# Last output-projection block: accumulation banks, completion signals, tail row means, and a shared inverse-root helper

A Trainium2 kernel in raw Bass, reviewed for correctness before it was run.

## The reference

~~~python
import jax, jax.numpy as jnp
from jax import lax
import numpy as np
D_MODEL = 2048
BATCH = 1
SEQ = 256
DEPTH = 2
N_MIXERS = 2
N_HEADS = 16
HEAD_DIM = D_MODEL // N_HEADS
ATTN_WIDTH = N_HEADS * HEAD_DIM
MOBA_BLOCK = 256
MOBA_TOPK = 3
Q_CHUNK = 8
ROPE_THETA = 10000.0
CONV_WIDTH = D_MODEL
CONV_K = 31
RMS_EPS = 1e-6
LN_EPS = 1e-5
NEG = -1e30
N_ATTN_LAYERS = (DEPTH + 1) // 2
N_CONV_LAYERS = DEPTH // 2
kernel_name = "hybrid_moba_conformer_sandwich"
def rms_norm(x, g):
    xf = x.astype(jnp.float32)
    y = xf * lax.rsqrt(jnp.mean(xf * xf, axis=-1, keepdims=True) + RMS_EPS)
    return (y * g.astype(jnp.float32)).astype(x.dtype)
def layer_norm(x, g, b):
    xf = x.astype(jnp.float32)
    mu = jnp.mean(xf, axis=-1, keepdims=True)
    var = jnp.mean(jnp.square(xf - mu), axis=-1, keepdims=True)
    y = (xf - mu) * lax.rsqrt(var + LN_EPS)
    return (y * g.astype(jnp.float32) + b.astype(jnp.float32)).astype(x.dtype)
def apply_rope(t):
    s, d = t.shape[2], t.shape[3]
    half = d // 2
    inv_freq = 1.0 / (ROPE_THETA ** (jnp.arange(half, dtype=jnp.float32) * 2.0 / d))
    ang = jnp.arange(s, dtype=jnp.float32)[:, None] * inv_freq[None, :]
    cos, sin = jnp.cos(ang), jnp.sin(ang)
    tf = t.astype(jnp.float32)
    t1, t2 = tf[..., :half], tf[..., half:]
    return jnp.concatenate([t1 * cos - t2 * sin, t2 * cos + t1 * sin], axis=-1).astype(t.dtype)
def moba_attention(q, k, v):
    b, h, s, d = q.shape
    nb = -(-s // MOBA_BLOCK)
    pad = nb * MOBA_BLOCK - s
    kp = jnp.pad(k, ((0, 0), (0, 0), (0, pad), (0, 0)))
    vp = jnp.pad(v, ((0, 0), (0, 0), (0, pad), (0, 0)))
    k_blk = kp.reshape(b, h, nb, MOBA_BLOCK, d)
    v_blk = vp.reshape(b, h, nb, MOBA_BLOCK, d)
    k_mean = jnp.mean(k_blk.astype(jnp.float32), axis=3)
    scale = d ** -0.5
    q_blk = jnp.arange(s) // MOBA_BLOCK
    gate = jnp.einsum('bhsd,bhnd->bhsn', q.astype(jnp.float32), k_mean)
    past = jnp.arange(nb)[None, :] < q_blk[:, None]
    gate = jnp.where(past, gate, NEG)
    kk = min(MOBA_TOPK, nb)
    _, sel = lax.top_k(gate, kk)
    sel_valid = sel < q_blk[:, None]
    b_idx = jnp.arange(b)[:, None, None, None]
    h_idx = jnp.arange(h)[None, :, None, None]
    n_chunks = s // Q_CHUNK
    def chunk(c):
        start = c * Q_CHUNK
        qc = lax.dynamic_slice_in_dim(q, start, Q_CHUNK, axis=2)
        selc = lax.dynamic_slice_in_dim(sel, start, Q_CHUNK, axis=2)
        validc = lax.dynamic_slice_in_dim(sel_valid, start, Q_CHUNK, axis=2)
        j = start // MOBA_BLOCK
        k_own = lax.dynamic_index_in_dim(k_blk, j, axis=2, keepdims=False)
        v_own = lax.dynamic_index_in_dim(v_blk, j, axis=2, keepdims=False)
        k_sel = k_blk[b_idx, h_idx, selc]
        v_sel = v_blk[b_idx, h_idx, selc]
        s_own = jnp.einsum('bhqd,bhkd->bhqk', qc, k_own).astype(jnp.float32) * scale
        s_sel = jnp.einsum('bhqd,bhqnkd->bhqnk', qc, k_sel).astype(jnp.float32) * scale
        qpos = start + jnp.arange(Q_CHUNK)
        kpos = j * MOBA_BLOCK + jnp.arange(MOBA_BLOCK)
        s_own = jnp.where(kpos[None, :] <= qpos[:, None], s_own, NEG)
        s_sel = jnp.where(validc[..., None], s_sel, NEG)
        scores = jnp.concatenate(
            [s_own, s_sel.reshape(b, h, Q_CHUNK, kk * MOBA_BLOCK)], axis=-1)
        p = jax.nn.softmax(scores, axis=-1).astype(v.dtype)
        p_own = p[..., :MOBA_BLOCK]
        p_sel = p[..., MOBA_BLOCK:].reshape(b, h, Q_CHUNK, kk, MOBA_BLOCK)
        return (jnp.einsum('bhqk,bhkd->bhqd', p_own, v_own)
                + jnp.einsum('bhqnk,bhqnkd->bhqd', p_sel, v_sel))
    outs = lax.map(chunk, jnp.arange(n_chunks))
    return outs.transpose(1, 2, 0, 3, 4).reshape(b, h, s, d)
def moba_mixer(hn, w_in, w_out):
    b, s, _ = hn.shape
    proj = hn @ w_in
    q, k, v, z = jnp.split(proj, 4, axis=-1)
    to_heads = lambda t: t.reshape(b, s, N_HEADS, HEAD_DIM).transpose(0, 2, 1, 3)
    q, k, v = apply_rope(to_heads(q)), apply_rope(to_heads(k)), to_heads(v)
    o = moba_attention(q, k, v).transpose(0, 2, 1, 3).reshape(b, s, ATTN_WIDTH)
    return (o * jax.nn.silu(z)) @ w_out
def conformer_mixer(hn, w_in, b_in, w_dw, b_dw, ln_g, ln_b, w_out, b_out):
    proj = hn @ w_in
    ab = proj[..., :2 * CONV_WIDTH] + b_in
    z = proj[..., 2 * CONV_WIDTH:]
    a, g = jnp.split(ab, 2, axis=-1)
    u = a * jax.nn.sigmoid(g)
    u = lax.conv_general_dilated(
        u, w_dw[:, None, :].astype(u.dtype), window_strides=(1,),
        padding=((CONV_K - 1, 0),), dimension_numbers=('NWC', 'WIO', 'NWC'),
        feature_group_count=CONV_WIDTH) + b_dw
    u = jax.nn.silu(layer_norm(u, ln_g, ln_b))
    return (u * jax.nn.silu(z)) @ w_out + b_out
def setup_inputs(seed: int = 0) -> dict:
    key = jax.random.key(seed)
    ks = jax.random.split(key, 16)
    f32 = jnp.float32
    nrm = lambda k, shape, scale: jax.random.normal(k, shape, f32) * scale
    return {
        "x": nrm(ks[0], (BATCH, SEQ, D_MODEL), 1.0),
        "pre_norm_g": 1.0 + nrm(ks[1], (DEPTH, D_MODEL), 0.05),
        "post_norm_g": 1.0 + nrm(ks[2], (DEPTH, D_MODEL), 0.05),
        "attn_w_in": nrm(ks[3], (N_ATTN_LAYERS, D_MODEL, 4 * ATTN_WIDTH), D_MODEL ** -0.5),
        "attn_w_out": nrm(ks[4], (N_ATTN_LAYERS, ATTN_WIDTH, D_MODEL), ATTN_WIDTH ** -0.5),
        "conv_w_in": nrm(ks[5], (N_CONV_LAYERS, D_MODEL, 3 * CONV_WIDTH), D_MODEL ** -0.5),
        "conv_b_in": nrm(ks[6], (N_CONV_LAYERS, 2 * CONV_WIDTH), 0.02),
        "conv_w_dw": nrm(ks[7], (N_CONV_LAYERS, CONV_K, CONV_WIDTH), CONV_K ** -0.5),
        "conv_b_dw": nrm(ks[8], (N_CONV_LAYERS, CONV_WIDTH), 0.02),
        "conv_ln_g": 1.0 + nrm(ks[9], (N_CONV_LAYERS, CONV_WIDTH), 0.05),
        "conv_ln_b": nrm(ks[10], (N_CONV_LAYERS, CONV_WIDTH), 0.02),
        "conv_w_out": nrm(ks[11], (N_CONV_LAYERS, CONV_WIDTH, D_MODEL), CONV_WIDTH ** -0.5),
        "conv_b_out": nrm(ks[12], (N_CONV_LAYERS, D_MODEL), 0.02),
    }
def reference(x, pre_norm_g, post_norm_g, attn_w_in, attn_w_out, conv_w_in, conv_b_in,
              conv_w_dw, conv_b_dw, conv_ln_g, conv_ln_b, conv_w_out, conv_b_out):
    for i in range(DEPTH):
        hn = rms_norm(x, pre_norm_g[i])
        li = i // N_MIXERS
        if i % N_MIXERS == 0:
            y = moba_mixer(hn, attn_w_in[li], attn_w_out[li])
        else:
            y = conformer_mixer(hn, conv_w_in[li], conv_b_in[li], conv_w_dw[li], conv_b_dw[li],
                                conv_ln_g[li], conv_ln_b[li], conv_w_out[li], conv_b_out[li])
        x = x + rms_norm(y, post_norm_g[i])
    return x
_drawn_inputs = setup_inputs
def setup_inputs(seed=0):
    import zlib
    import numpy as np
    out = dict(_drawn_inputs(seed))
    spreads = {}
    factors = {'conv_b_in': 4.332, 'conv_ln_b': 4.847}
    for name, (base, spread) in spreads.items():
        noise = np.random.default_rng([zlib.crc32(name.encode()), seed]).standard_normal(out[name].shape)
        drawn = base * np.exp(spread * noise) if base else spread * noise
        out[name] = __import__('jax').numpy.asarray(drawn.astype(out[name].dtype))
    for name, factor in factors.items():
        out[name] = (out[name] * factor).astype(out[name].dtype)
    return out
~~~

## The kernel before

This version failed with a data race:

~~~text
PsumBankConflict: PSUM bank conflict (core 0): DVE READ(acc) and the earlier PE WRITE(acc) both use PSUM bank 3, partitions 0-31, and nothing orders them: the earlier instruction is PE instruction #3969 and engine DVE is only synchronized with PE instructions through #3965. Two engines may not access one 2048-byte PSUM bank within the same 32-partition quadrant at the same time, reads included and whether or not their bytes overlap (here partitions 0-127 on PE and 0-127 on DVE): the bank is one single-ported RAM per partition and the hardware does not arbitrate. On trn2 the NEFF runs to completion and NRT reports TRAINIUM_NC_ERROR_TYPE_PSUM_COLLISION (NRT_EXEC_COMPLETED_WITH_ERR, code 1004), a colliding read can return corrupted data and a colliding Activation or DVE write is mostly dropped; measured for every pairing of a PE write, an Activation read or write and a DVE read or write in one block, clean across quadrants and across banks. Order the two with a semaphore wait, or put them on different banks. (neuron-cc's scheduler fences such pairs, in a pass concourse does not run; Tile serializes the accesses to each PSUM bank.)
Prior Instruction I-3638 :  PE Matmult out=[dt.float32@acc_set+1792:[[2048, 128], [1, 256]]] in=[dt.float32r@w_hi_50_set+768:[[4096, 128], [1, 256]], dt.float32r@vT_hi_76_set+2432:[[4096, 128], [1, 128]]] start_tensor_calc=False stop_tensor_calc=False tile_size=(128, 128) tile_position=(0, 0) 
[cut]
~~~

Parts that the change does not touch are left out, as marked.

~~~python
import numpy as np
from contextlib import ExitStack
import concourse.bass as bass
from concourse import mybir
P = 128
SEQ = 256
D = 2048
MT = SEQ // P
KT = D // P
NCOL = 512
SL_K = 2
SLICES = KT // SL_K
RING = 4
LOADS = 4
G = 4
NG = D // NCOL
HALF = 64
TAPS = 31
PAD = TAPS - 1
UW = PAD + SEQ
SCALE = float(P) ** -0.5
RMS_EPS = 1e-6
LN_EPS = 1e-5
S_QKVZ = 0
S_OUT0 = S_QKVZ + 4 * NG * SLICES
S_AG = S_OUT0 + NG * SLICES
S_Z = S_AG + 2 * NG * SLICES
S_OUT1 = S_Z + NG * SLICES
V_PRE0, V_PRE1, V_BA, V_BG, V_BDW, V_LNG, V_LNB = range(0, 7 * KT, KT)
NPRE = 2 * KT
NVEC = 5 * KT
ROOT_AT = 30
FINAL_AT = (28, 30)
ROWS_AT = (7, 9, 11, 26)
LEAD = 2
SPLIT_AFTER = ((0,), (1,), (2,), (3,), (4, 5), (6,), (7, 8), (9,))
SQUARES_AFTER = (1, 2, 3, 5)
STAGED = (4, 1)
OUT_PARTS = ([slice(c, c + NCOL) for c in range(0, D, NCOL)],
             [slice(0, 768), slice(768, 1408), slice(1408, 1792), slice(1792, D)])
HALVES = (slice(0, NCOL // 2), slice(NCOL // 2, NCOL))
DW_ROWS = TAPS * KT // 4
def build(nc, x, pre_g, post_g, w_in0, w_out0, w_in1, b_in, w_dw, b_dw, ln_g, ln_b, w_out1, b_out,
          rope_cos, rope_sin, identity, causal, out):
    f32, f32r = mybir.dt.float32, mybir.dt.float32r
    ALU, ACT, AX = mybir.AluOpType, mybir.ActivationFunctionType, mybir.AxisListType
    ctx = ExitStack()
    with ctx:
        def sem(name):
            return ctx.enter_context(nc.semaphore(name))
        arena = ctx.enter_context(nc.sbuf_tensor("arena", [P, 207 * 256], f32))
        KB = 1024
# ... lines 53 to 65 left out
        A = 80 * KB
# ... lines 67 to 69 left out
        B = 112 * KB
# ... lines 71 to 93 left out
        C = 176 * KB
# ... lines 95 to 130 left out
        acc = ctx.enter_context(nc.psum_tensor("acc", [P, 2, MT, NCOL], f32))
        X = [ctx.enter_context(nc.psum_tensor(f"X{i}", [P, NCOL], f32)) for i in range(4)]
# ... lines 133 to 200 left out
        def cols(w):
            return w.rearrange("(t p) n -> p t n", p=P)
        def rounds(first, it, per, s):
            return it * (per // RING) + (first + s) // RING + 1
        def loaded(first, it, per, s):
# ... lines 206 to 212 left out
        def _(sp):
            def load(first, it, per, j, w, col):
                u = first // 2 + j
                slot = u % LOADS
                if first or not isinstance(it, int) or it or j >= LOADS:
                    for i in (0, 1):
                        sp.wait_ge(lo_ready[(2 * u + i) % RING],
                                   rounds(first - 2 * LOADS, it, per, 2 * j + i))
                kg = j % 4
# ... lines 222 to 227 left out
            wv = cols(w_in0[0])
            def half_load(n, half, done):
                k = 2 * SL_K * n + SL_K * half
                sp.dma_start(raw[:, n, half * SL_K:(half + 1) * SL_K], wv[:, k:k + SL_K, 0:NCOL]).then_inc(done, 16)
            half_load(0, 0, half_in[0])
            c = slice(SEQ, NCOL)
# ... lines 234 to 256 left out
            for j in range(16):
                load(S_OUT0, 0, 32, j, w_out0[0], (j // 4) * NCOL)
                if j == 3:
                    sp.wait_ge(w_used[RING - 1], rounds(S_OUT0, 0, 0, -1))
                    sp.dma_start(gpost0[:], post_g[0:1].to_broadcast([P, D])).then_inc(gpost0_in, 16)
            with sp.Fori(0, NG) as i:
                for j in range(8):
                    u = S_AG // 2 + j
                    for r in (0, 1):
                        sp.wait_ge(lo_ready[(2 * u + r) % RING], rounds(S_AG - 2 * LOADS, i, 16, 2 * j + r))
                    kg = j % 4
                    for e in (0, 1):
# ... lines 269 to 275 left out
            for j in range(16):
                load(S_OUT1, 0, 32, j, w_out1[0], (j // 4) * NCOL)
                if j == 5:
                    sp.wait_ge(fT_done, NG)
                    sp.dma_start(gpost1[:], post_g[1:2].to_broadcast([P, D])).then_inc(bcast1_in, 16)
                    sp.dma_start(bout[:], b_out[0:1].to_broadcast([P, D])).then_inc(bcast1_in, 16)
            ov = out.rearrange("b (m p) n -> p (b m) n", p=P)
            n = 0
# ... lines 284 to 290 left out
        def _(pe):
            def slice_products(first, it, per, s, hi, lo, by_row=False):
                slot = s % RING
                par = ((first + s) // SLICES) % 2
                pe.wait_ge(lo_ready[slot], rounds(first, it, per, s))
                order = [(i, m) for i in range(SL_K) for m in range(MT)]
                if by_row:
                    order.sort(key=lambda im: im[1])
                for n, (i, m) in enumerate(order):
# ... lines 300 to 306 left out
                    if by_row and n == SL_K - 1:
                        last.then_inc(row0_done, 1)
                last.then_inc(w_used[slot], 1)
            def pair_T(rows, bank, tile):
                for i in range(2):
                    for m in range(MT):
# ... lines 313 to 315 left out
            def acc_free(b):
# ... lines 317 to 321 left out
                if o >= 32:
                    pe.wait_ge(y_ready, MT * (o - 31))
            def input_T(layer, h):
                if layer == 0:
# ... lines 326 to 336 left out
            def staged_products(layer, first, h):
# ... lines 338 to 344 left out
                for p, (xs, ws, needs) in enumerate(passes):
                    for which, count in needs:
                        pe.wait_ge(which, count)
                    for i in range(SL_K):
                        k = SL_K * h + i
                        for m in range(MT):
                            last = nc.tensor.matmul(acc[:, first // SLICES % 2, m], xs[:, k, m * P:(m + 1) * P],
                                                    ws[:, slot, i], start=(k == 0 and p == 0), stop=False)
                last.then_inc(w_used[slot], 1)
            def first_block(layer, first, per):
                for h in range(SLICES):
# ... lines 356 to 369 left out
            pe.wait_ge(pre_in, 16)
            nc.tensor.transpose(X[3][:, 0:NPRE], pre_rows[:], ident[0:NPRE, 0:NPRE]).then_inc(vec_T, 1)
            keep_clock(5)
            input_T(0, 1)
# ... lines 374 to 402 left out
            def group(g, first):
                for s in range(SLICES if first else 0, 4 * SLICES):
                    if s % SLICES == 0 and not (first and s < 2 * SLICES):
                        pe.wait_ge(rows_out, 4 * g + s // SLICES - 1)
                    slice_products(S_QKVZ, g, 32, s, xT_hi, xT_lo)
                    if s == 3 and not first:
                        gated_T(g - 1)
                    if s == 9 and first:
                        pe.wait_ge(vec_in, 16 * 4)
                        nc.tensor.transpose(X[1][:, 0:NVEC], vec_rows[:], ident[0:NVEC, 0:NVEC])
                        pe.wait_ge(dw_in, 16)
                        for q in range(4):
                            last = nc.tensor.transpose(X[0][:, q * DW_ROWS:(q + 1) * DW_ROWS], dw_rows[:, q, :],
                                                       ident[0:DW_ROWS, 0:DW_ROWS])
                        last.then_inc(vec_T, 1)
# ... lines 418 to 444 left out
            with pe.Fori(1, NG) as g:
                group(g, False)
            for s in range(4 * SLICES):
                if s % SLICES == 0:
                    acc_free(16 + s // SLICES)
                if s % 2 == 0 and s < SLICES:
                    pe.wait_ge(ulo_ready, s // 2 + 1)
                slice_products(S_OUT0, 0, 0, s, uT_hi, uT_lo, by_row=(s == 4 * SLICES - 1))
# ... lines 453 to 467 left out
            def two_blocks(i, first):
                for s in range(SLICES if first else 0, 2 * SLICES):
                    if s % SLICES == 0:
                        if first:
                            acc_free(20 + s // SLICES)
                        else:
                            pe.wait_ge(rows_out, 20 + 2 * i + s // SLICES - 1)
                    slice_products(S_AG, i, 16, s, xT_hi, xT_lo)
                    if s == 1 and not first:
                        conv_input_pair(2 * i - 1, 1, False)
                    if s == 9:
                        conv_input_pair(2 * i, 0, first)
            two_blocks(0, True)
            with pe.Fori(1, NG) as i:
                two_blocks(i, False)
            def conv_rows(j):
                pe.wait_ge(conv_done, G * (j + 1))
                if j:
                    pe.wait_ge(c_ready, MT * j)
                else:
                    pe.wait_ge(sig_ready, 2 * NG)
                for m in range(MT):
                    for c in range(G):
                        last = nc.tensor.transpose(X[3 - 3 * m][:, c * P:(c + 1) * P],
                                                   cT[:, G * j + c, m * P:(m + 1) * P], ident[:])
                    last.then_inc(cR_done, 1)
            def final_T(n):
                pe.wait_ge(norm_ready, n + 1)
                pe.wait_ge(rows_out, 28 + n + 1)
                if n:
                    pe.wait_ge(silu_ready, n)
                    pe.wait_ge(t_ready, n)
                for b in range(2):
                    pair_T(c_row, X[b], 4 * n + 2 * b)
                    last = pair_T(z_row1, X[2 + b], 4 * n + 2 * b)
                last.then_inc(fT_done, 1)
            for s in range(4 * SLICES):
                if s % SLICES == 0:
                    acc_free(28 + s // SLICES)
                slice_products(S_Z, 0, 0, s, xT_hi, xT_lo)
                if s == 1:
                    conv_input_pair(2 * NG - 1, 1, False)
                if s in ROWS_AT:
                    conv_rows(ROWS_AT.index(s))
                if s in FINAL_AT:
                    final_T(FINAL_AT.index(s))
            for s in range(4 * SLICES):
                if s % SLICES == 0:
                    acc_free(32 + s // SLICES)
                if s < SLICES and s % 2 == 0:
                    pe.wait_ge(vlo_ready, s // 2 + 1)
                if s < 4 * SLICES - RING:
                    slice_products(S_OUT1, 0, 0, s, vT_hi, vT_lo)
                if s in (0, 2):
                    final_T(2 + s // 2)
            def last_products(m, c):
                for s in range(4 * SLICES - RING, 4 * SLICES):
                    slot = s % RING
                    pe.wait_ge(lo_ready[slot], rounds(S_OUT1, 0, 0, s))
                    for i in range(SL_K):
                        k = SL_K * (s % SLICES) + i
                        rows = slice(m * P, (m + 1) * P)
                        a = acc[:, 1, m, c]
                        nc.tensor.matmul(a, vT_hi[:, k, rows], w_hi[:, slot, i, c], start=False, stop=False)
                        nc.tensor.matmul(a, vT_hi[:, k, rows], w_lo[:, slot, i, c], start=False, stop=False)
                        last = nc.tensor.matmul(a, vT_lo[:, k, rows], w_hi[:, slot, i, c], start=False,
                                                stop=(k == KT - 1 and c.stop == NCOL))
                return last
            last_products(0, slice(0, NCOL)).then_inc(row0_done, 1)
            for c in HALVES:
                last_products(1, c).then_inc(half_done, 1)
        @block.scalar
        def _(act):
            def high(first, it, per, s):
                u = first // 2 + s // 2
                slot = s % RING
                if isinstance(it, int) and first + it == 0 and s in (0, 2):
                    act.wait_ge(half_in[s // 2], 16)
                else:
                    act.wait_ge(raw_ready[u % LOADS], loaded(first, it, per, s))
                if first or not isinstance(it, int) or it or s >= RING:
                    act.wait_ge(w_used[slot], rounds(first - RING, it, per, s))
                half = s % 2
                nc.scalar.activation(w_hi[:, slot], raw[:, u % LOADS, 2 * half:2 * half + 2], ACT.Copy
                                     ).then_inc(hi_ready[slot], 1)
            def block_rows(first, it, per, s, dst, scale, func=ACT.Copy):
                act.wait_ge(w_used[RING - 1], rounds(first, it, per, s))
                par = ((first + s) // SLICES) % 2
                for m in range(MT):
                    last = nc.scalar.activation(dst[:, m], acc[:, par, m], func, scale=scale[:, m:m + 1])
                last.then_inc(rows_out, 1)
            def input_high(layer, n, vcol):
                act.wait_ge(xT_done, SLICES * layer + n + 1)
                for c in range(2):
                    t = 2 * n + c
                    last = nc.scalar.activation(
                        xT_hi[:, t], X[n % 4][:, c * SEQ:(c + 1) * SEQ], ACT.Copy,
                        scale=vec[:, vcol + t:vcol + t + 1])
                last.then_inc(xhi_ready, 1)
            def squares(junk, row, m, n, before):
                if before:
                    act.wait_ge(ssq_ready, before)
                nc.scalar.activation(junk, row, ACT.Square, accum_out=ssq[:, m, n:n + 1]).then_inc(ssq_ready, 1)
            act.dma_start(pre_rows[:], pre_g.rearrange("l (t c) -> (l t) c", c=P)).then_inc(pre_in, 16)
            act.wait_ge(vec_T, 1)
            nc.scalar.activation(vec[:, 0:NPRE], X[3][:, 0:NPRE], ACT.Copy).then_inc(vec_ready, 1)
            act.wait_ge(vec_ready, 1)
            def input_squares(junk, n, m, before):
                squares(junk, xrow[:, m, n * NCOL:(n + 1) * NCOL], m, n, before)
            act.wait_ge(x0_in, 16)
            for h in range(SLICES):
                input_high(0, h, V_PRE0)
                for s in SPLIT_AFTER[h]:
# ... lines 581 to 593 left out
            def group_end(s, g):
                if s == 3:
                    if not (isinstance(g, int) and g == 0):
                        act.wait_ge(u_ready, g)
                    block_rows(S_QKVZ, g, 32, 31, z_row, rms[0], ACT.Silu)
                if s == 7:
                    heads_high(g)
            def exponentials(g, h, first):
                if h == 0 and not first:
                    act.wait_ge(pT_done, G * g)
                act.wait_ge(negmax_ready, G * g + h + 1)
                for m in range(MT):
                    c = slice(0, P) if m == 0 else slice(P, 3 * P)
                    last = nc.scalar.activation(probs[:, h, c], X[h][:, c], ACT.Exp, bias=neg_max[:, h, m:m + 1],
                                                scale=SCALE, accum_out=row_sum[:, h, m:m + 1])
                last.then_inc(p_ready, 1)
            def group(g, first):
                for s in range(SLICES + LEAD if first else 0, 4 * SLICES):
                    high(S_QKVZ, g, 32, s)
                    if not first:
                        group_end(s, g - 1)
                    if s == 12 and first:
                        act.wait_ge(vec_T, 2)
                        nc.scalar.activation(vec[:, NPRE:NPRE + NVEC], X[1][:, 0:NVEC], ACT.Copy)
                        nc.scalar.activation(taps[:], X[0][:, 0:TAPS * KT], ACT.Copy).then_inc(vec_ready, 1)
                    if s == 11:
                        if first:
                            act.wait_ge(rms_ready, 1)
                        block_rows(S_QKVZ, g, 32, 7, q_row, rms[0])
                    if s == 18:
                        act.wait_ge(qT_done, g + 1)
# ... lines 625 to 627 left out
                    if s == 19:
                        block_rows(S_QKVZ, g, 32, 15, k_row, rms[0])
                    if s == 24:
                        act.wait_ge(kT_done, g + 1)
# ... lines 632 to 634 left out
                    if s == 27:
                        if not first:
                            act.wait_ge(pv_done, g)
                        block_rows(S_QKVZ, g, 32, 23, v_row, rms[0])
                    if s in (26, 27, 28, 29):
                        exponentials(g, s - 26, first)
            group(0, True)
            with act.Fori(1, NG) as g:
                group(g, False)
            def out0_squares(n):
                for m in range(MT):
                    if n == NG - 1 and m == 0:
                        act.wait_ge(row0_done, 1)
                    else:
                        act.wait_ge(w_used[RING - 1], rounds(S_OUT0, 0, 0, 8 * n + 7))
                    squares(junk1[:], acc[:, n % 2, m], m, n, 8 + MT * n + m)
                act.wait_ge(ssq_ready, 8 + MT * (n + 1))
                act.sem_inc(rows_out, 1)
            for s in range(4 * SLICES):
# ... lines 654 to 681 left out
            def two_blocks(i, first):
                for s in range(SLICES + LEAD if first else 0, 2 * SLICES):
# ... lines 684 to 688 left out
                    if s == 11:
                        if first:
                            act.wait_ge(rms_ready, 3)
                        block_rows(S_AG, i, 16, 7, ag_row[:, 0], rms[2])
                    if s == 13:
# ... lines 694 to 724 left out
            def final_high(n):
                act.wait_ge(t_ready, n + 1)
                nc.scalar.activation(vT_hi[:, 4 * n:4 * n + 4], t_buf[:], ACT.Copy).then_inc(vhi_ready, 1)
            def out1_squares(n):
                for m in range(MT):
                    act.wait_ge(y_ready, MT * n + m + 1)
                    squares(junk1[:], y1[:, m, n * NCOL:(n + 1) * NCOL], m, n, 24 + MT * n + m)
            for s in range(4 * SLICES):
# ... lines 733 to 741 left out
            last_col = (NG - 1) * NCOL
            act.wait_ge(y_ready, MT * (NG - 1) + 1)
            squares(junk1[:], y1[:, 0, last_col:D], 0, NG - 1, 30)
            for j in range(2):
                act.wait_ge(y_ready, MT * (NG - 1) + 2 + j)
                act.wait_ge(ssq_ready, 31 + j)
                c = slice(last_col + HALVES[j].start, last_col + HALVES[j].stop)
                nc.scalar.activation(junk1[:, 0:NCOL // 2], y1[:, 1, c], ACT.Square, accum_out=ssq_half[:, j:j + 1]
                                     ).then_inc(ssq_ready, 1)
        @block.vector
        def _(dve):
            def low(first, it, per, s):
                u = first // 2 + s // 2
                slot = s % RING
                half = s % 2
                dve.wait_ge(hi_ready[slot], rounds(first, it, per, s))
                nc.vector.tensor_tensor(w_lo[:, slot], raw[:, u % LOADS, 2 * half:2 * half + 2], rd(w_hi, slot),
                                        ALU.subtract).then_inc(lo_ready[slot], 1)
            def input_low(layer, n, vcol):
                dve.wait_ge(xhi_ready, SLICES * layer + n + 1)
# ... lines 762 to 768 left out
            def mean_square(first):
                nc.vector.tensor_scalar(mean_sq, first, 1.0 / D, RMS_EPS, ALU.mult, ALU.add).then_inc(ms_ready, 1)
            def mean_of_parts(ready, count):
                dve.wait_ge(ssq_ready, ready)
                nc.vector.reduce_sum(mean_sum, ssq, AX.X).then_inc(sum_ready, 1)
                dve.wait_ge(sum_ready, count)
                mean_square(mean_sum)
            for h in range(SLICES):
# ... lines 777 to 832 left out
            def out0_rows(n, ms=(0, 1)):
                if n == 0:
                    dve.wait_ge(gpost0_in, 16)
                for m in ms:
                    dve.wait_ge(ssq_ready, 8 + MT * n + m + 1)
                    c = slice(n * NCOL, (n + 1) * NCOL)
                    last = nc.vector.tensor_tensor(y0[:, m, c], acc[:, n % 2, m], gpost0[:, c], ALU.mult)
                    if m == 1:
                        last.then_inc(acc_read, 1)
            for s in range(4 * SLICES):
                low(S_OUT0, 0, 0, s)
                group_end(s, NG - 1)
                if s % SLICES == 3 and s > SLICES:
                    out0_rows(s // SLICES - 1)
            def mean_but_last(ready, count):
                dve.wait_ge(ssq_ready, ready)
                nc.vector.reduce_sum(mean_sum, ssq[:, :, 0:NG - 1], AX.X).then_inc(sum_ready, 1)
                dve.wait_ge(sum_ready, count)
                nc.vector.tensor_scalar(mean_part, mean_sum, 1.0 / D, RMS_EPS, ALU.mult, ALU.add
                                        ).then_inc(part_ready, 1)
            def mean_with_last(ready, part):
                dve.wait_ge(ssq_ready, ready)
                dve.wait_ge(part_ready, part)
                nc.vector.scalar_tensor_tensor(out=mean_sq, in0=ssq[:, :, NG - 1], scalar=1.0 / D, in1=mean_part,
                                               op0=ALU.mult, op1=ALU.add).then_inc(ms_ready, 1)
            mean_but_last(14, 2)
            out0_rows(NG - 1, (0,))
            def residual(c, r, y, done):
                for m in range(MT):
                    last = nc.vector.scalar_tensor_tensor(
                        out=xrow[:, m, c], in0=y[:, m, c], scalar=rms[r][:, m:m + 1], in1=xrow[:, m, c],
                        op0=ALU.mult, op1=ALU.add)
                last.then_inc(done, 1)
            mean_with_last(16, 1)
            out0_rows(NG - 1, (1,))
            dve.wait_ge(rms_ready, 2)
            dve.wait_ge(acc_read, NG)
            residual(slice(0, SEQ), 1, y0, x1_ready)
            for h in range(SLICES):
                if h + 1 < SLICES:
                    residual(slice((h + 1) * SEQ, (h + 2) * SEQ), 1, y0, x1_ready)
                input_low(1, h, V_PRE1)
            dve.wait_ge(x1_ready, SLICES)
# ... lines 876 to 878 left out
            def conv_tap(tile, c, k, steps):
                part = X[2][:, c * SEQ:(c + 1) * SEQ]
                last = k == TAPS - 1
                u = u_pad[:, bass.ds(tile, 1), k:k + SEQ]
                out_ = cT[:, bass.ds(tile, 1)] if last else part
                if k == 0:
                    ins = nc.vector.tensor_scalar(part, u, taps[:, bass.ds(tile, 1)],
                                                  vec[:, bass.ds(tile + V_BDW, 1)], ALU.mult, ALU.add)
                else:
                    dve.wait_ge(conv_step, steps)
                    ins = nc.vector.scalar_tensor_tensor(
                        out=out_, in0=u, scalar=taps[:, bass.ds(tile + k * KT, 1)], in1=part,
                        op0=ALU.mult, op1=ALU.add)
                ins.then_inc(conv_done if last else conv_step, 1)
            per_pair = 2 * (TAPS - 1)
            with dve.Fori(0, SLICES) as h:
                dve.wait_ge(sig_ready, h + 1)
                pair = u_pad[:, bass.ds(h * 2, 2), PAD:UW]
                nc.vector.tensor_tensor(pair, pair, sig[:, bass.ds(h % 2, 1)].rearrange(
                    "p b c r -> p (b c) r"), ALU.mult).then_inc(gated, 1)
                dve.wait_ge(gated, h + 1)
                for k in range(TAPS):
# ... lines 901 to 907 left out
            for m in range(MT):
                nc.vector.bn_aggr(mv[:, m], bn[:, m]).then_inc(mv_ready, 1)
            dve.wait_ge(mv_ready, MT)
            nc.vector.tensor_scalar(var_eps, mv[:, :, 1], LN_EPS, None, ALU.add).then_inc(var_ready, 1)
            dve.wait_ge(rstd_ready, 1)
            for n in range(NG):
                for m in range(MT):
                    c = c_row[:, m, n * NCOL:(n + 1) * NCOL]
                    last = nc.vector.tensor_scalar(c, c, mv[:, m, 0:1], rstd[:, m:m + 1], ALU.subtract, ALU.mult)
                last.then_inc(norm_ready, 1)
            for n in range(NG):
                dve.wait_ge(silu_ready, n + 1)
                for b in range(2):
                    part = t_buf[:, 2 * b:2 * b + 2]
                    last = nc.vector.tensor_tensor(part, part, X[2 + b][:].rearrange("p (t r) -> p t r", t=2), ALU.mult)
                last.then_inc(t_ready, 1)
                dve.wait_ge(vhi_ready, n + 1)
                nc.vector.tensor_tensor(vT_lo[:, 4 * n:4 * n + 4], t_buf[:], vT_hi[:, 4 * n:4 * n + 4].bitcast(f32),
                                        ALU.subtract).then_inc(vlo_ready, 1)
            def out1_biased(n, m):
                if n == NG - 1:
                    dve.wait_ge(row0_done, 2)
                else:
                    dve.wait_ge(w_used[RING - 1], rounds(S_OUT1, 0, 0, 8 * n + 7))
                if n == 0:
                    dve.wait_ge(bcast1_in, 32)
                c = slice(n * NCOL, (n + 1) * NCOL)
                nc.vector.tensor_tensor(y1[:, m, c], acc[:, n % 2, m], bout[:, c], ALU.add).then_inc(y_ready, 1)
            def out1_gained(n, m):
                dve.wait_ge(y_ready, MT * n + m + 1)
                c = slice(n * NCOL, (n + 1) * NCOL)
                nc.vector.tensor_tensor(yg1[:, m, c], y1[:, m, c], gpost1[:, c], ALU.mult).then_inc(yg_ready, 1)
            for s in range(SLICES, 4 * SLICES):
                low(S_OUT1, 0, 0, s)
                if s % SLICES == 3:
                    for m in range(MT):
                        out1_biased(s // SLICES - 1, m)
                    for m in range(MT):
                        out1_gained(s // SLICES - 1, m)
            mean_but_last(30, 4)
            out1_biased(NG - 1, 0)
            out1_gained(NG - 1, 0)
            def last_biased(j):
                dve.wait_ge(half_done, j + 1)
                h = HALVES[j]
                c = slice((NG - 1) * NCOL + h.start, (NG - 1) * NCOL + h.stop)
                nc.vector.tensor_tensor(y1[:, 1, c], acc[:, 1, 1, h], bout[:, c], ALU.add).then_inc(y_ready, 1)
            def last_gained(j):
                dve.wait_ge(y_ready, MT * (NG - 1) + 2 + j)
                h = HALVES[j]
                c = slice((NG - 1) * NCOL + h.start, (NG - 1) * NCOL + h.stop)
                nc.vector.tensor_tensor(yg1[:, 1, c], y1[:, 1, c], gpost1[:, c], ALU.mult).then_inc(yg_ready, 1)
            def last_residual(m, c):
                nc.vector.scalar_tensor_tensor(
                    out=xrow[:, m, c], in0=yg1[:, m, c], scalar=rms[3][:, m:m + 1], in1=xrow[:, m, c],
                    op0=ALU.mult, op1=ALU.add).then_inc(o_ready, 1)
            dve.wait_ge(ssq_ready, 31)
            dve.wait_ge(part_ready, 2)
            nc.vector.scalar_tensor_tensor(out=mean_sq[:, 0:1], in0=ssq[:, 0, NG - 1:NG], scalar=1.0 / D,
                                           in1=mean_part[:, 0:1], op0=ALU.mult, op1=ALU.add).then_inc(ms_ready, 1)
            last_biased(0)
            last_gained(0)
            dve.wait_ge(rms_ready, 4)
            dve.wait_ge(yg_ready, MT * (NG - 1) + 1)
            for c in OUT_PARTS[0][0:3]:
                last_residual(0, c)
            dve.wait_ge(ssq_ready, 32)
            nc.vector.scalar_tensor_tensor(out=part_half, in0=ssq_half[:, 0:1], scalar=1.0 / D,
                                           in1=mean_part[:, 1:2], op0=ALU.mult, op1=ALU.add).then_inc(half_part, 1)
            last_biased(1)
            last_residual(0, OUT_PARTS[0][3])
            last_gained(1)
            dve.wait_ge(ssq_ready, 33)
            dve.wait_ge(half_part, 1)
            nc.vector.scalar_tensor_tensor(out=mean_sq[:, 1:2], in0=ssq_half[:, 1:2], scalar=1.0 / D,
                                           in1=part_half, op0=ALU.mult, op1=ALU.add).then_inc(ms_ready, 1)
            dve.wait_ge(rms_ready, 5)
            dve.wait_ge(yg_ready, MT * NG + 1)
            for c in OUT_PARTS[1]:
                last_residual(1, c)
        @block.gpsimd
        def _(pool):
            nc.gpsimd.memset(idle[:], 0.0).then_inc(const_set, 1)
            nc.gpsimd.memset(m_half, -0.5).then_inc(const_set, 1)
            pool.wait_ge(const_set, 2)
            def inverse_root(out_, in_, ready, count, done):
                pool.wait_ge(ready, count)
                nc.gpsimd.tensor_tensor(out_, in_, m_half, ALU.pow).then_inc(done, 1)
            inverse_root(rms[0], mean_sq, ms_ready, 1, rms_ready)
            pool.wait_ge(rope_in, 48)
            def rotate(row, block_no, steps):
                pool.wait_ge(rows_out, block_no)
                for m in range(MT):
                    v = row[:, m].rearrange("p (h d) -> p h d", h=G)
                    t = rope_t[:, m].rearrange("p (h d) -> p h d", h=G)
                    for a in range(2):
                        o = slice(a * HALF, (a + 1) * HALF)
                        w = slice((1 - a) * HALF, (2 - a) * HALF)
                        last = nc.gpsimd.tensor_tensor(
                            t[:, :, o], v[:, :, w], sin_t[:, m:m + 1, o].to_broadcast([P, G, HALF]), ALU.mult)
                last.then_inc(rope_step, 1)
                pool.wait_ge(rope_step, steps + 1)
                for m in range(MT):
                    v = row[:, m].rearrange("p (h d) -> p h d", h=G)
                    last = nc.gpsimd.tensor_tensor(v, v, cos_t[:, m:m + 1, :].to_broadcast([P, G, P]), ALU.mult)
                last.then_inc(rope_step, 1)
                pool.wait_ge(rope_step, steps + 2)
                last = nc.gpsimd.tensor_tensor(row[:], row[:], rope_t[:], ALU.add)
                last.then_inc(rope_step, 1)
            with pool.Fori(0, NG) as g:
                rotate(q_row, 4 * g + 1, 6 * g)
                rotate(k_row, 4 * g + 2, 6 * g + 3)
            def low(first, it, per, s):
                u = first // 2 + s // 2
                slot = s % RING
                half = s % 2
                pool.wait_ge(hi_ready[slot], rounds(first, it, per, s))
                nc.gpsimd.tensor_tensor(w_lo[:, slot], raw[:, u % LOADS, 2 * half:2 * half + 2], rd(w_hi, slot),
                                        ALU.subtract).then_inc(lo_ready[slot], 1)
            for s in range(RING - 1):
                low(S_AG, 0, 16, s)
            inverse_root(rms[1], mean_sq, ms_ready, 2, rms_ready)
            for s in range(RING - 1, 10):
                low(S_AG, 0, 16, s)
            inverse_root(rms[2], mean_sq, ms_ready, 3, rms_ready)
            for s in range(10, 2 * SLICES):
                low(S_AG, 0, 16, s)
            with pool.Fori(1, NG) as j:
                for s in range(2 * SLICES):
                    low(S_AG, j, 16, s)
            for s in range(4 * SLICES):
                if s == ROOT_AT:
                    inverse_root(rstd, var_eps, var_ready, 1, rstd_ready)
                low(S_Z, 0, 0, s)
            for s in range(SLICES):
                low(S_OUT1, 0, 0, s)
            for m in range(MT):
                pool.wait_ge(ms_ready, 4 + m)
                nc.gpsimd.tensor_tensor(rms[3][:, m:m + 1], mean_sq[:, m:m + 1], m_half[:, m:m + 1], ALU.pow
                                        ).then_inc(rms_ready, 1)
_ROPE_THETA = 10000.0
def kernel(x, pre_norm_g, post_norm_g, attn_w_in, attn_w_out, conv_w_in, conv_b_in, conv_w_dw, conv_b_dw,
           conv_ln_g, conv_ln_b, conv_w_out, conv_b_out):
    import concourse.bacc as bacc
    from concourse.bass_utils import run_bass_kernel_spmd
    inv_freq = (1.0 / (_ROPE_THETA ** (np.arange(HALF, dtype=np.float32) * 2.0 / P))).astype(np.float32)
    ang = np.arange(SEQ, dtype=np.float32)[:, None] * inv_freq[None, :]
    cos, sin = np.cos(ang), np.sin(ang)
    by_row = lambda a: np.ascontiguousarray(a.reshape(MT, P, P).transpose(1, 0, 2), np.float32)
    ins = dict(
        x=x, pre_g=pre_norm_g, post_g=post_norm_g, w_in0=attn_w_in, w_out0=attn_w_out, w_in1=conv_w_in,
        b_in=conv_b_in, w_dw=conv_w_dw, b_dw=conv_b_dw, ln_g=conv_ln_g, ln_b=conv_ln_b, w_out1=conv_w_out,
        b_out=conv_b_out,
        rope_cos=by_row(np.concatenate([cos, cos], 1)), rope_sin=by_row(np.concatenate([-sin, sin], 1)),
        identity=np.eye(P, dtype=np.float32), causal=np.triu(np.full((P, P), -1e30, np.float32), 1))
    nc = bacc.Bacc("TRN2", target_bir_lowering=False, num_devices=1)
    arrays, args = {}, {}
    for name, value in ins.items():
        a = np.ascontiguousarray(value)
        arrays[f"in_{name}"] = a
        args[name] = nc.dram_tensor(f"in_{name}", a.shape, mybir.dt.from_np(a.dtype), kind="ExternalInput").ap()
    args["out"] = nc.dram_tensor("out", (1, SEQ, D), mybir.dt.float32, kind="ExternalOutput").ap()
    build(nc, **args)
    r = run_bass_kernel_spmd(nc, [arrays], core_ids=[0])
    return r.results[0]["out"]
~~~

## The change

The last 512-column block of the second output projection finishes row tile 0 first and then row tile 1 in two 256-column halves, so that bias, gain, squares and residual of one part overlap the products of the next. Row tile 1 now accumulates its halves in `X[0]` and `X[1]`, which are idle by then, so VectorE can read one half while TensorE writes the other. `last_products` takes the slice, the row tile, the destination and the columns, and serves all eight slices of the block. On the Pool side `inverse_root` takes its exponent as an argument, and the last two roots use it as well.

~~~diff
--- before.py
+++ after.py
@@ -510,33 +510,40 @@
                 if s in ROWS_AT:
                     conv_rows(ROWS_AT.index(s))
                 if s in FINAL_AT:
                     final_T(FINAL_AT.index(s))
+            def last_products(s, m, bank, c):
+                slot = s % RING
+                pe.wait_ge(lo_ready[slot], rounds(S_OUT1, 0, 0, s))
+                for i in range(SL_K):
+                    k = SL_K * (s % SLICES) + i
+                    rows = slice(m * P, (m + 1) * P)
+                    nc.tensor.matmul(bank, vT_hi[:, k, rows], w_hi[:, slot, i, c], start=(k == 0), stop=False)
+                    nc.tensor.matmul(bank, vT_hi[:, k, rows], w_lo[:, slot, i, c], start=False, stop=False)
+                    last = nc.tensor.matmul(bank, vT_lo[:, k, rows], w_hi[:, slot, i, c], start=False,
+                                            stop=(k == KT - 1))
+                return last
             for s in range(4 * SLICES):
                 if s % SLICES == 0:
                     acc_free(32 + s // SLICES)
                 if s < SLICES and s % 2 == 0:
                     pe.wait_ge(vlo_ready, s // 2 + 1)
-                if s < 4 * SLICES - RING:
+                if s < 3 * SLICES:
                     slice_products(S_OUT1, 0, 0, s, vT_hi, vT_lo)
+                elif s < 4 * SLICES - RING:
+                    last_products(s, 0, acc[:, 1, 0], slice(0, NCOL))
+                    for j in range(2):
+                        last = last_products(s, 1, X[j][:, HALVES[j]], HALVES[j])
+                    last.then_inc(w_used[s % RING], 1)
                 if s in (0, 2):
                     final_T(2 + s // 2)
-            def last_products(m, c):
+            for s in range(4 * SLICES - RING, 4 * SLICES):
+                last = last_products(s, 0, acc[:, 1, 0], slice(0, NCOL))
+            last.then_inc(row0_done, 1)
+            for j in range(2):
                 for s in range(4 * SLICES - RING, 4 * SLICES):
-                    slot = s % RING
-                    pe.wait_ge(lo_ready[slot], rounds(S_OUT1, 0, 0, s))
-                    for i in range(SL_K):
-                        k = SL_K * (s % SLICES) + i
-                        rows = slice(m * P, (m + 1) * P)
-                        a = acc[:, 1, m, c]
-                        nc.tensor.matmul(a, vT_hi[:, k, rows], w_hi[:, slot, i, c], start=False, stop=False)
-                        nc.tensor.matmul(a, vT_hi[:, k, rows], w_lo[:, slot, i, c], start=False, stop=False)
-                        last = nc.tensor.matmul(a, vT_lo[:, k, rows], w_hi[:, slot, i, c], start=False,
-                                                stop=(k == KT - 1 and c.stop == NCOL))
-                return last
-            last_products(0, slice(0, NCOL)).then_inc(row0_done, 1)
-            for c in HALVES:
-                last_products(1, c).then_inc(half_done, 1)
+                    last = last_products(s, 1, X[j][:, HALVES[j]], HALVES[j])
+                last.then_inc(half_done, 1)
         @block.scalar
         def _(act):
             def high(first, it, per, s):
                 u = first // 2 + s // 2
@@ -946,26 +953,27 @@
                         out1_gained(s // SLICES - 1, m)
             mean_but_last(30, 4)
             out1_biased(NG - 1, 0)
             out1_gained(NG - 1, 0)
-            def last_biased(j):
-                dve.wait_ge(half_done, j + 1)
-                h = HALVES[j]
-                c = slice((NG - 1) * NCOL + h.start, (NG - 1) * NCOL + h.stop)
-                nc.vector.tensor_tensor(y1[:, 1, c], acc[:, 1, 1, h], bout[:, c], ALU.add).then_inc(y_ready, 1)
-            def last_gained(j):
-                dve.wait_ge(y_ready, MT * (NG - 1) + 2 + j)
-                h = HALVES[j]
-                c = slice((NG - 1) * NCOL + h.start, (NG - 1) * NCOL + h.stop)
-                nc.vector.tensor_tensor(yg1[:, 1, c], y1[:, 1, c], gpost1[:, c], ALU.mult).then_inc(yg_ready, 1)
             def last_residual(m, c):
                 nc.vector.scalar_tensor_tensor(
                     out=xrow[:, m, c], in0=yg1[:, m, c], scalar=rms[3][:, m:m + 1], in1=xrow[:, m, c],
                     op0=ALU.mult, op1=ALU.add).then_inc(o_ready, 1)
-            dve.wait_ge(ssq_ready, 31)
-            dve.wait_ge(part_ready, 2)
-            nc.vector.scalar_tensor_tensor(out=mean_sq[:, 0:1], in0=ssq[:, 0, NG - 1:NG], scalar=1.0 / D,
-                                           in1=mean_part[:, 0:1], op0=ALU.mult, op1=ALU.add).then_inc(ms_ready, 1)
+            def last_mean(ready, m):
+                dve.wait_ge(ssq_ready, ready)
+                dve.wait_ge(part_ready, 2)
+                nc.vector.scalar_tensor_tensor(out=mean_sq[:, m:m + 1], in0=ssq[:, m, NG - 1:NG], scalar=1.0 / D,
+                                               in1=mean_part[:, m:m + 1], op0=ALU.mult, op1=ALU.add
+                                               ).then_inc(ms_ready, 1)
+            last_mean(31, 0)
+            def last_biased(j):
+                dve.wait_ge(half_done, j + 1)
+                c = slice((NG - 1) * NCOL + HALVES[j].start, (NG - 1) * NCOL + HALVES[j].stop)
+                nc.vector.tensor_tensor(y1[:, 1, c], X[j][:, HALVES[j]], bout[:, c], ALU.add).then_inc(y_ready, 1)
+            def last_gained(j):
+                dve.wait_ge(y_ready, MT * (NG - 1) + 2 + j)
+                c = slice((NG - 1) * NCOL + HALVES[j].start, (NG - 1) * NCOL + HALVES[j].stop)
+                nc.vector.tensor_tensor(yg1[:, 1, c], y1[:, 1, c], gpost1[:, c], ALU.mult).then_inc(yg_ready, 1)
             last_biased(0)
             last_gained(0)
             dve.wait_ge(rms_ready, 4)
             dve.wait_ge(yg_ready, MT * (NG - 1) + 1)
@@ -989,12 +997,12 @@
         def _(pool):
             nc.gpsimd.memset(idle[:], 0.0).then_inc(const_set, 1)
             nc.gpsimd.memset(m_half, -0.5).then_inc(const_set, 1)
             pool.wait_ge(const_set, 2)
-            def inverse_root(out_, in_, ready, count, done):
+            def inverse_root(out_, in_, power, ready, count, done):
                 pool.wait_ge(ready, count)
-                nc.gpsimd.tensor_tensor(out_, in_, m_half, ALU.pow).then_inc(done, 1)
-            inverse_root(rms[0], mean_sq, ms_ready, 1, rms_ready)
+                nc.gpsimd.tensor_tensor(out_, in_, power, ALU.pow).then_inc(done, 1)
+            inverse_root(rms[0], mean_sq, m_half, ms_ready, 1, rms_ready)
             pool.wait_ge(rope_in, 48)
             def rotate(row, block_no, steps):
                 pool.wait_ge(rows_out, block_no)
                 for m in range(MT):
@@ -1025,27 +1033,25 @@
                 nc.gpsimd.tensor_tensor(w_lo[:, slot], raw[:, u % LOADS, 2 * half:2 * half + 2], rd(w_hi, slot),
                                         ALU.subtract).then_inc(lo_ready[slot], 1)
             for s in range(RING - 1):
                 low(S_AG, 0, 16, s)
-            inverse_root(rms[1], mean_sq, ms_ready, 2, rms_ready)
+            inverse_root(rms[1], mean_sq, m_half, ms_ready, 2, rms_ready)
             for s in range(RING - 1, 10):
                 low(S_AG, 0, 16, s)
-            inverse_root(rms[2], mean_sq, ms_ready, 3, rms_ready)
+            inverse_root(rms[2], mean_sq, m_half, ms_ready, 3, rms_ready)
             for s in range(10, 2 * SLICES):
                 low(S_AG, 0, 16, s)
             with pool.Fori(1, NG) as j:
                 for s in range(2 * SLICES):
                     low(S_AG, j, 16, s)
             for s in range(4 * SLICES):
                 if s == ROOT_AT:
-                    inverse_root(rstd, var_eps, var_ready, 1, rstd_ready)
+                    inverse_root(rstd, var_eps, m_half, var_ready, 1, rstd_ready)
                 low(S_Z, 0, 0, s)
             for s in range(SLICES):
                 low(S_OUT1, 0, 0, s)
             for m in range(MT):
-                pool.wait_ge(ms_ready, 4 + m)
-                nc.gpsimd.tensor_tensor(rms[3][:, m:m + 1], mean_sq[:, m:m + 1], m_half[:, m:m + 1], ALU.pow
-                                        ).then_inc(rms_ready, 1)
+                inverse_root(rms[3][:, m:m + 1], mean_sq[:, m:m + 1], m_half[:, m:m + 1], ms_ready, 4 + m, rms_ready)
 _ROPE_THETA = 10000.0
 def kernel(x, pre_norm_g, post_norm_g, attn_w_in, attn_w_out, conv_w_in, conv_b_in, conv_w_dw, conv_b_dw,
            conv_ln_g, conv_ln_b, conv_w_out, conv_b_out):
     import concourse.bacc as bacc
~~~

## The check

The check is the build for the chip, then a run in the instruction-level simulator with its race detector on. The run must end, and the outputs must be finite and agree with the reference within bounds. The ways it can end:

A. it passes
B. a data race: two accesses to the same memory (SBUF, PSUM or DRAM) that nothing orders, a PSUM bank conflict among them
C. a semaphore race: a wait that different increments can meet, or an increment or clear that is not ordered with a wait and can change what the wait sees
D. deadlock or hang: instructions wait on each other for ever, whether the build finds the cycle, the simulator stops, or the run times out
E. NaN or inf turns up in an output or on the way
F. wrong values: finite, but they differ from the reference by more than the check allows
G. a read of memory that was never written or still holds another tile's data, or an access out of bounds
H. the build refuses the kernel: no space, an operand or instruction that the hardware rules do not allow, or a check of the builder such as low-precision accumulation
I. the chip stops the program with an error

## The review, before the run

**Bank conflict being repaired.** `acc` is [P, 2, 2, 512] fp32, four banks of 2 KiB, and each `X[i]` fills one bank. The old failure was `last_biased(0)` reading the first half of `acc[:, 1, 1]` while TensorE wrote the second half. The Trainium skill's "PSUM — Partial Sum Buffer" page makes the unit of conflict the bank and 32-partition quadrant, so disjoint columns did not help.

The parts now lie as follows:
- Row 0 is in `acc[:, 1, 0]`.
- Half 0 of row 1 is in `X[0]`, and half 1 is in `X[1]`.
- `out1_biased(3, 0)` waits `row0_done` 2, and TensorE never writes that bank again.
- `last_biased(0)` waits `half_done` 1, after which TensorE writes only `X[1]`.
- `last_biased(1)` waits `half_done` 2, the last product.
- `out1_biased(2, m)` reads `acc[:, 0]`, which the new slices never touch.

**Reuse of `X[0]` and `X[1]` (least trusted).** `final_T(3)` writes them at s = 2, and the silu step that increments `silu_ready` consumes them; that code is left out. The new writes start at s = 24. TensorE has passed `pe.wait_ge(vlo_ready, s // 2 + 1)` with value 4 at s = 6. VectorE gives that fourth increment only after `dve.wait_ge(silu_ready, n + 1)` with n = 3, and after its own multiply. ScalarE's reads are therefore ordered before the new writes by a chain of two semaphores. After `final_T(3)`, no other writer of `X` appears in the OUT1 loop, which is shown whole.

**Row 0 bank.** S_OUT1 is 256 and (256 + 24) // 8 = 35, which is odd, so `acc[:, 1, 0]` has the right parity. `acc_free(35)` still runs at s = 24.

**Accumulation flags.** k = 2 * (s % 8) + i runs 0 to 15 over s = 24..31. Each of the three destinations gets one `start` at k = 0 and one `stop` at k = 15. They are three separate banks, so the bank-wide clearing of written bits described on the same page cannot hit another open group. VectorE reads only `X[0][:, 0:256]` and `X[1][:, 256:512]`, exactly what was written. Nothing reads `acc[:, 1, 1]` for block 3.

**Weight ring.** For s = 24..27 `w_used[s % RING]` is incremented once, on the last product of the slice. ScalarE's `high(28)` needs (252 + 28) // 4 + 1 = 71, and slice 24 brings the count to (256 + 24) // 4 + 1 = 71. Slices 28..31 stay in their four slots and are read three times without a release, as before. Repeated `lo_ready` waits on a value already reached are harmless.

**Tail counts.**
- `y_ready`: 6 after three blocks, then 7, 8, 9. ScalarE waits 7, 8, 9.
- `ssq_ready`: 30, then 31, 32, 33, matching the VectorE waits.
- `yg_ready`: waits of 7 and 9 against 6 + 1 + 2 increments.
- `ms_ready` reaches 4 and 5, and Pool waits `4 + m`. `rms_ready` reaches 4 and 5.
- `row0_done`: one from OUT0's last slice, one here.

**Deadlock.** VectorE issues `low(31)` before it waits for `row0_done`. Pool does its remaining `low` calls before the final roots. No cycle appears.

**Means and helper.** `last_mean(31, 0)` is the old inline code. Row 1 still adds both `ssq_half` parts to `mean_part`, so nothing is counted twice. All five `inverse_root` calls pass a power, and the Pool block is shown whole. The single-column power operands are the same slices as before.

**Operands.** `w_hi[:, slot, i, c]` and the N = 256 products already ran in the old version. Output slices are [128, 512] or [128, 256] within one bank. The arithmetic is the same three-product split.

**What remains.** The old run stopped at `last_biased(0)`, so the final gains, residuals and output stores were not exercised there. Their visible counts close; the arena layout and the store loop are hidden and unchanged.

Chances: A 89%, B 4%, C 1%, D 1%, E 1%, F 2%, G 1%, H 1%, I 0%.

Forecast: A

## The result

The version passed the check. It also gave the right result on a Trainium2 chip.

## Why

**What the earlier run decides.** The version before failed on PSUM bank 3, DVE read against PE write. The printed matmul writes `acc` at element 1792 of each partition. That is 3 * 512 + 256, so it is the second half of `acc[:, 1, 1]`.

Its weight offset 768 is slot 0, i = 1, column 256. Its `vT_hi` offset 2432 is 9 * 256 + 128, so k = 9 and m = 1. With k = 2 * (s % 8) + i, that is slice 28 of the second half.

VectorE was synchronized through #3965, four PE instructions earlier. Three products for i = 0 and the first for i = 1 make four. This fits #3965 as the end of the first half, whose `half_done` releases `last_biased(0)`. That read shared its bank with the second half still being written.

**Why the new layout holds.** The halves accumulate in `X[j][:, HALVES[j]]`, and each `X[i]` is [128, 512] fp32, one whole bank. When `last_biased(0)` passes `dve.wait_ge(half_done, j + 1)` with value 1, TensorE writes only `X[1]`. `last_biased(1)` waits for value 2, after the last product. Row 0 stays in `acc[:, 1, 0]`, and the read in `out1_biased(3, 0)` follows `row0_done`. Splitting the columns but keeping one bank would have been the old failure again.

**Reuse of the X banks.** `final_T(3)` writes `X[0]` and `X[1]` at s = 2. TensorE then waits at s = 6 for `vlo_ready` 4. VectorE gives that increment only after `silu_ready` 4 and its own multiply. The new products begin at s = 24. The ScalarE lines that read the banks are left out, but the passing race detector found no unordered pair.

**A complete sum in the new bank.** The old `last_products` used `start=False`, since slices 24 to 27 had already gone through `slice_products`, whose matmul lines are left out. The new one opens each group with `start=(k == 0)` at slice 24, and slices 24 to 27 also go to the new banks. With `start=False` kept, the first product could have added onto the transposes left in `X`. The Trainium skill's "PSUM — Partial Sum Buffer" page says a matmul without the flag adds wherever the written bit is set. If only slices 28 to 31 had moved, k = 0 to 7 would have been missing from row tile 1.

**Weight slots.** For slices 24 to 27, `last.then_inc(w_used[s % RING], 1)` is on the last of the slice's products, after row 0 and both halves. ScalarE's `high(28)` needs (252 + 28) // 4 + 1 = 71, and slice 24 brings the count to 71. An increment on the row 0 product would have let slot 0 be overwritten before row 1 read it. One increment per call would have run the count ahead.

**Tail.** `y_ready` reaches 7, 8 and 9, and `ssq_ready` 31, 32 and 33, as the waits ask. The helper change keeps the same operands and counts: `ms_ready, 4 + m`.

**Not settled.** Apart from the shared bank, which is the version before, the slips above were not run. Most of the body of `acc_free` is left out. The call at s = 24 is unchanged, and the earlier run got past it to slice 28.

## On a chip

This version also gave the right result on a Trainium2 chip, but a simulator pass alone does not show what PSUM contents and written bits left by an earlier kernel do. The Trainium skill's "PSUM — Partial Sum Buffer" page says both persist from one kernel to the next, so a group without a first `start` could depend on what ran before; here every new group has `start=(k == 0)`. For the accuracy of the split products and of `ALU.pow` beyond that one run, nothing is shown.

## The review in hindsight

The review forecast A, and that is the result. The deciding step was to place each part of the last block in its own bank and then ask what TensorE still writes when each read is released: "after which TensorE writes only `X[1]`".

It then took the question that a move into borrowed banks raises, who used them last. It closed that through `vlo_ready` 4 and `silu_ready` 4 rather than by the distance between s = 2 and s = 24. It also checked that each new destination has one `start` at k = 0, and worked out 71 against 71 for slot 0.

One step was thin: "`acc_free(35)` still runs at s = 24" names the wait without showing that it can be met. The earlier run settles that. Its printed matmul decodes to slice 28, so TensorE had already passed the same wait, and the change does not move it ahead of what it waits for.

## What to carry to other kernels

When a consumer reads part of a PSUM result while the producer goes on, give the parts separate banks, since disjoint columns of one bank still conflict within a 32-partition quadrant. When an accumulation moves to another bank, check that all of its slices move, that its first matmul opens the group with `start`, and that the bank's last readers are ordered before that matmul by a semaphore chain. When one slice is consumed by several calls on one engine and the waits count one release per slice, release its buffer once, on the last instruction that reads it.
